# A change to a kernel

A Trainium2 kernel in raw Bass. Each change is traced through the code before it is run; then its result is given, and at the end why.

## The inputs

From the reference program:

~~~python
D_MODEL = 1024
BATCH = 1
SEQ = 256
DEPTH = 2
N_MIXERS = 2
N_MAMBA = (DEPTH + 1) // 2
N_MOBA = DEPTH // 2
SSM_EXPAND = 2
SSM_D_INNER = SSM_EXPAND * D_MODEL
SSM_HEAD_DIM = 64
SSM_HEADS = SSM_D_INNER // SSM_HEAD_DIM
SSM_GROUPS = 8
SSM_HEADS_PER_GROUP = SSM_HEADS // SSM_GROUPS
SSM_STATE = 128
SSM_CONV = 4
SSM_CHUNK = 256
SSM_CONV_DIM = SSM_D_INNER + 2 * SSM_GROUPS * SSM_STATE
SSM_IN_DIM = SSM_D_INNER + SSM_CONV_DIM + SSM_HEADS
ATTN_HEAD_DIM = 64
ATTN_HEADS = D_MODEL // ATTN_HEAD_DIM
MOBA_BLOCK = 256
MOBA_TOPK = 3
MOBA_Q_CHUNK = 16
ALIBI_MAX_BIAS = 8.0
D_FF = 2816
RMS_EPS = 1e-6
N_CONV_LAYERS = (DEPTH + N_MIXERS - 1) // N_MIXERS
N_NSA_LAYERS = DEPTH // N_MIXERS
CONV_WIDTH = 31
N_HEADS = 16
HEAD_DIM = 64
N_KV = 4
GROUP = N_HEADS // N_KV
ROT_DIM = HEAD_DIM // 4
ROPE_THETA = 500000.0
CMP_LEN = 32
CMP_STRIDE = 16
CMP_HIDDEN = 256
SEL_LEN = 64
SEL_TOPK = 16
WINDOW = 512
Q_BLOCK = 128
FFN_CONV_WIDTH = 3
EPS = 1e-6
PROJ_COLS = sum(PROJ_SIZES)
def setup_inputs(seed=0):
    out = dict(first_inputs(seed))
    for name, value in second_inputs(seed + 1).items():
        if name != "x":
            out[name + "_2"] = value
    return out
def setup_inputs(seed=0):
    import zlib
    import numpy as np
    out = dict(_drawn_inputs(seed))
    spreads = {}
    factors = {'ssm_conv_b': 6.036,
     'ssm_d': 4.882,
     'ssm_norm_w': 2.967,
     'conv_b_pw1_2': 3.838,
     'conv_ln_b_2': 4.021,
     'nsa_q_norm_2': 8.0,
     'nsa_kc_norm_2': 8.0,
     'nsa_ks_norm_2': 8.0,
     'nsa_kw_norm_2': 8.0,
     'nsa_pe_k_2': 8.0,
     'ffn_b_dw_2': 4.318}
    for name, (base, spread) in spreads.items():
        noise = np.random.default_rng([zlib.crc32(name.encode()), seed]).standard_normal(out[name].shape)
        drawn = base * np.exp(spread * noise) if base else spread * noise
        out[name] = __import__('jax').numpy.asarray(drawn.astype(out[name].dtype))
    for name, factor in factors.items():
        out[name] = (out[name] * factor).astype(out[name].dtype)
    return out
~~~

## The kernel

This version passes the check below. Parts that the changes do not touch are left out, as marked.

~~~python
from contextlib import ExitStack
import numpy as np
import concourse.bass as bass
from concourse import mybir
F32 = mybir.dt.float32
BF16 = mybir.dt.bfloat16
F32R = mybir.dt.float32r
ALU = mybir.AluOpType
ACT = mybir.ActivationFunctionType
AX_X = mybir.AxisListType.X
P = 128
L = 256
D = 1024
KD = D // P
# ... lines 15 to 17 left out
INNER = 2048
KI = INNER // P
SH = 32
GRP = 8
HPG = SH // GRP
AH = 16
HD = 64
NB = 3
NCMP = 15
EPS = 1e-6
TRI = L + P
SLOT = 2048
RING = 6
MRING = 3
GATE_SLOT = 8
MSLOTS = 12
NMOD = 6
MOD_ORDER = list(range(8)) + list(range(12, 24)) + list(range(8, 12)) + list(range(24, 72))
FOLD_AT = (2, 4, 7)
FSLOTS = 3 * PAIRS
LAYERS = [("ffn0", FSLOTS), ("ssm", 24 + 8), ("ffn1", FSLOTS), ("ffn2", FSLOTS), ("moba", 12 + 4),
          ("ffn3", FSLOTS), ("conf", 8 + 4), ("cffn0", FSLOTS), ("nsa", 10 + 4 + 4), ("cffn1", FSLOTS)]
AT_SLOT = {}
SLOTS = 0
for _name, _n in LAYERS:
    AT_SLOT[_name] = SLOTS
# ... lines 44 to 63 left out
def constants():
# ... lines 65 to 71 left out
    tri = [(s0 + i[:, None] <= t[None, :]).astype(np.float32) for s0 in (0, P)]
    put("tri", np.concatenate([tri[0], tri[1][:, P:]], 1))
    sq = np.concatenate([1 - tri[0], (1 - tri[1])[:, P:]], 1) * np.float32(-1e30)
# ... lines 75 to 101 left out
        self.eng, self.sem, self.n, self.off = eng, sem, 0, 0
    def link(self, ins, behind=0):
        ins.then_inc(self.sem, 1)
        self.n += 1
        self.eng.wait_ge(self.sem, self.n + self.off - behind)
def build(nc, x_in, c_in, vec_in, small_in, con_in, mod_in, w_in, out):
    with ExitStack() as ctx:
        def sb(name, shape, dt=F32):
            return ctx.enter_context(nc.sbuf_tensor(name, shape, dt))
        def sem(name):
            return ctx.enter_context(nc.semaphore(name))
        ring = sb("ring", [P, RING, SLOT])
        mring = sb("mring", [P, MRING, 2, D])
# ... lines 115 to 117 left out
        ones = sb("ones", [P, P])
# ... lines 119 to 122 left out
        H = sb("H", [P, KD, L])
        rstd = sb("rstd", [P, 2 * L])
# ... lines 125 to 130 left out
        ARENA = 24000
        arena_at = nc.sbuf_base
        arena = sb("arena", [P, ARENA])
        def part(at, *shape):
            n = int(np.prod(shape))
            assert at + n <= ARENA
            v = arena[:, at:at + n]
            if len(shape) == 2:
                return v.rearrange("p (a b) -> p a b", a=shape[0])
            if len(shape) == 3:
                return v.rearrange("p (a b c) -> p a b c", a=shape[0], b=shape[1])
            return v
        def rounded(name, at, *shape):
            assert at + int(np.prod(shape)) <= ARENA
            return nc.alloc_sbuf_tensor_at(name, [P, *shape], F32R, offset=arena_at + 4 * at)
        act_buf = part(0, 2, L)
        hid_hi = rounded("hid_hi", 2 * L, 4, L)
        hid_lo = rounded("hid_lo", 6 * L, 4, L)
        H_hi = rounded("H_hi", 10 * L, KD, L)
        H_lo = nc.alloc_sbuf_tensor_at("H_lo", [P, KD, L], F32R, offset=h_at)
        SPLIT_AT = [ARENA - 2 * SLOT * i for i in (1, 2, 3)]
        w_hi = [rounded(f"w_hi{i}", a, SLOT) for i, a in enumerate(SPLIT_AT)]
        w_lo = [rounded(f"w_lo{i}", a + SLOT, SLOT) for i, a in enumerate(SPLIT_AT)]
        Z = part(0, KI, L)
        XBC = part(KI * L, 2 * KI, L)
# ... lines 156 to 176 stand in the diff
        V = part(4096, 2, D)
        O = part(6144, KD, L)
        LAG = 3
        PBUF = LAG + 1
        def pairs_of(at, n):
            return part(at, n, 2, TRI)
        PT = pairs_of(8192, 2)
        nmax = part(8192 + 4 * TRI, PBUF, 2, 2)
        psum_ = part(8192 + 4 * TRI + 4 * PBUF, PBUF, 2, 2)
        HR = nc.alloc_sbuf_tensor_at("HR", [P, KD * L + 2 * L], F32, offset=h_at)
# ... lines 187 to 192 left out
        KS = part(10130, 2, L)
        KW = part(10642, 2, L)
        KC = part(11154, 2, L)
        VC = part(11666, 2, L)
# ... lines 197 to 217 left out
        taps = part(4864, TAPS, L)
        acc = ctx.enter_context(nc.psum_tensor("acc", [P, 4, 512], F32))
        up = ctx.enter_context(nc.psum_tensor("up", [P, 2, 512], F32))
        stat = ctx.enter_context(nc.psum_tensor("stat", [P, 512], F32))
# ... lines 222 to 229 stand in the diff
            return con[:, CON[name] + a:CON[name] + b]
        ident = cs("ident", 0, P)
        vec_landed, con_landed, small_landed, x_landed = (sem(s) for s in (
            "vec_landed", "con_landed", "small_landed", "x_landed"))
        slot_landed = [sem(f"slot_landed{i}") for i in range(RING)]
        mod_landed = [sem(f"mod_landed{i}") for i in range(MRING)]
        late_landed = [sem(f"late_landed{i}") for i in range(MRING)]
        slot_done = sem("slot_done")
        lead_ready = sem("lead_ready")
        sqz_used = sem("sqz_used")
# ... lines 240 to 242 left out
        mod_used = sem("mod_used")
# ... lines 244 to 250 left out
        sq_ready = sem("sq_ready")
# ... lines 252 to 257 left out
        pair_free = sem("pair_free")
# ... lines 259 to 268 left out
        misc_ready = sem("misc_ready")
        xt_ready = sem("xt_ready")
        misc_used = sem("misc_used")
        aux_v = sem("aux_v")
# ... lines 273 to 279 stand in the diff
        y_free = sem("y_free")
        score_ready = sem("score_ready")
        mask_done = sem("mask_done")
        max_ready = sem("max_ready")
# ... lines 284 to 324 left out
        def _(sp):
            sp.dma_start(cact[:, :], c_in).then_inc(c_landed, 16)
            sp.dma_start(vec[:, :], vec_in).then_inc(vec_landed, 16)
            def load_mod(n, m, wait):
                if wait is not None:
                    sp.wait_ge(mod_used, wait)
                sp.dma_start(mring[:, n % MRING, :, :], mod_in[m]).then_inc(mod_landed[n % MRING], 16)
# ... lines 332 to 334 left out
            sp.dma_start(con[:, :], con_in).then_inc(con_landed, 16)
            for n in range(MRING, GATE_SLOT):
                load_mod(n, n, n - MRING + 1)
            for j in range(RING):
                sp.dma_start(ring[:, j, :], w_in[j]).then_inc(slot_landed[j], 16)
            sp.dma_start(small[:, :], small_in).then_inc(small_landed, 16)
            with sp.Fori(1, SLOTS // RING) as it:
                for j in range(RING):
                    sp.wait_ge(slot_done, (it - 1) * RING + j + 1)
                    sp.dma_start(ring[:, j, :], w_in[it * RING + j]).then_inc(slot_landed[j], 16)
            sp.wait_ge(x_ready, XR["end"])
            sp.dma_start(out, X[:, :, :]).then_inc(out_stored, 16)
# ... lines 347 to 355 stand in the diff
                    pool.tensor_tensor(O_lo[:, j, :], O[:, j, :], O_hi[:, j, :].bitcast(F32), ALU.subtract).then_inc(h_ready, 1)
                units = list(units)
                per = len(units) // KD
                for u in range(len(units) + 1):
                    if u < len(units):
                        b = u % PBUF
                        pool.wait_ge(norm_ready, base["u"] + u + 1)
                        for tt, (c0, c1) in enumerate(((0, P), (P, TRI))):
                            ins = pool.tensor_tensor(Pb[b][:, :, c0:c1], Pb[b][:, :, c0:c1],
                                                     psum_[:, b, tt, :].unsqueeze(2).to_broadcast([P, 2, c1 - c0]),
                                                     ALU.mult)
                        ins.then_inc(p_ready, 1)
                    t = u - LAG - 3
                    if t >= 0 and (t + 1) % per == 0:
# ... lines 370 to 375 stand in the diff
                for tap in range(1, 31):
                    n = 30 * i + tap - 1
                    pool.wait_ge(tap_ready, 31 * i + tap + 1)
                    pool.tensor_tensor(CV[:, m, :], CV[:, m, :], taps[:, n % (TAPS - 1), :], ALU.add).then_inc(tap_added, 1)
# ... lines 380 to 382 left out
        def _(pe):
            state = dict(h=0, free=0, sq=0, misc=0, split=0, hid=0, rcp=0, presum=0, conv=0)
            mm = pe.matmul
            def landed(n, it=0):
                pe.wait_ge(slot_landed[n % RING], 16 * (n // RING + 1) + it * 16)
                return ring[:, n % RING, :]
            def sum_tiles(src, n, presum=True):
# ... lines 390 to 392 left out
                for m in range(n):
# ... lines 394 to 396 left out
                    if not presum or m:
                        pe.wait_ge(sq_ready, state["sq"])
# ... lines 399 to 482 left out
            def project_out(n0, src):
                for j in range(4):
                    w = landed(n0 + j)
                    for k in range(KD):
# ... lines 487 to 489 left out
                        for e in range(2):
                            ins = mm(acc[:, j, e * L:(e + 1) * L], w[:, k * L + e * P:k * L + (e + 1) * P],
                                     src[:, k, :], start=(k == 0 and e == 0), stop=(k == KD - 1),
                                     skip_group_check=True)
                    ins.then_inc(slot_done, 1)
            def misc_step(ins):
                ins.then_inc(misc_ready, 1)
                state["misc"] += 1
            def misc_wait():
                pe.wait_ge(misc_used, state["misc"])
            def ssm(n0):
                f0, s0 = state["free"], state["split"]
                pe.wait_ge(split_ready, s0 + 1)
                for k in range(KD):
                    state["h"] += 1
                    pe.wait_ge(h_ready, state["h"])
                    for tt in range(2):
                        dst, rows = misc[:, tt * SH:(tt + 1) * SH], slice(tt * P, (tt + 1) * P)
# ... lines 508 to 510 left out
                misc_step(ins)
                def pair_of(n, it=0):
                    pe.wait_ge(split_ready, s0 + n + 2 + it * RING)
                    if n >= 2:
                        pe.wait_ge(pair_free, f0 + n - 1 + it * RING)
                    for k in range(KD):
                        for e in range(2):
                            ins = three(up[:, n % 2, e * L:(e + 1) * L], buffer_of(n0, n % 2),
                                        slice(k * L + e * P, k * L + (e + 1) * P), H_hi_ssm[:, k, :], H_lo[:, k, :],
                                        start=(k == 0 and e == 0), stop=(k == KD - 1))
# ... lines 521 to 597 stand in the diff
                    for k in range(KI):
                        if m == 0:
                            state["h"] += 1
                            pe.wait_ge(h_ready, state["h"])
                        ins = three(acc_t(m), buffer_of(n0, 24 + m), slice(k * P, (k + 1) * P), Z_hi[:, k, :],
                                    Z_lo[:, k, :], start=(k == 0 and m % 2 == 0), stop=(k == KI - 1))
                    ins.then_inc(slot_done, 1)
                    if m == 0:
                        spread_root()
            def value_pairs(n0, count):
                for j in range(count):
                    pe.wait_ge(pair_free, state["free"] - 1)
                    w = landed(n0 + j)
                    for k in range(KD):
                        for tt in range(2):
                            ins = mm(up[:, state["free"] % 2, tt * L:(tt + 1) * L], H[:, k, tt * P:(tt + 1) * P],
                                     w[:, k * L:(k + 1) * L], start=(k == 0 and tt == 0), stop=(k == KD - 1),
                                     skip_group_check=True)
                    ins.then_inc(slot_done, 1)
                    state["free"] += 1
            def pairs(n0, count):
                for j in range(count):
                    if j >= 2:
                        pe.wait_ge(pair_free, state["free"] - 1)
                    pair(n0 + j, up[:, state["free"] % 2, :], H, first=(j == 0))
                    state["free"] += 1
            def attention(units, base, Pb, out=None):
# ... lines 625 to 627 left out
                for u in range(n + LAG + 1):
# ... lines 629 to 649 left out
                    if u >= LAG + 1:
# ... lines 651 to 655 left out
                        dst = [up[rows, a["tile"] % 2, 0:L] for e, rows in both]
# ... lines 657 to 702 left out
            def sum_tiles_plain(src):
                for i, m in enumerate(CONV_ORDER):
# ... lines 705 to 709 left out
                    ins = mm(stat[:, 0:L], ones[:, :], src[:, m, :], start=(i == 0), stop=(i == KD - 1),
                             skip_group_check=True)
# ... lines 712 to 717 left out
            def nsa(n0):
# ... lines 719 to 816 left out
                for tt in range(2):
                    for j in range(KD):
                        ins = mm(acc[:, tt, j * HD:(j + 1) * HD], Q[:, j, tt * P:(tt + 1) * P],
                                 kdiag[:, (j // 4) * HD:(j // 4 + 1) * HD], start=(j == 0), stop=True,
                                 skip_group_check=True)
# ... lines 822 to 857 left out
        def _(act):
            state = dict(x=0, h=0, xn=0, stat=0, free=0, hid=0, silu=0, dwc=0, misc=0, aux_v=0, mod=0)
            order = Chain(act, s_done)
            def root(width):
                state["stat"] += 1
                act.wait_ge(stat_ready, state["stat"])
                act.activation(rtok[:, :], stat[:, 0:2], ACT.Sqrt, scale=1.0 / width,
                               bias=eps[:, 0:1]).then_inc(root_ready, 1)
# ... lines 866 to 902 left out
            def ffn(n0, conv=False):
                high(n0, 2)
                def after(s, it):
# ... lines 906 to 918 left out
                    if f is not None:
                        act.wait_ge(pair_free, state["free"] + f + 1 + it * 4)
                        if f >= 2:
                            act.wait_ge(slot_done, n0 + 3 * (f // 2) - 1 + it * 6)
                        act.activation(hid_hi[:, f % 4, :], a, ACT.Copy).then_inc(hid_hi_ready, 1)
# ... lines 924 to 937 left out
            def ssm(n0):
                v, e, lnu, u = (soft[:, i].rearrange("p a h -> p (a h)") for i in range(4))
                f0, silu0 = state["free"], state["silu"]
                def lead(s):
                    act.wait_ge(slot_done, n0 + s + 1)
                    for t in range(2):
                        c = 2 * s + t
                        ins = act.activation(XBC[:, c, :], up[:, s % 2, t * L:(t + 1) * L], ACT.Identity,
                                             scale=v1("conv_w", 96 + c), bias=v1("conv_b", c))
                    ins.then_inc(lead_ready, 1)
                def silu(s):
                    act.wait_ge(pair_free, f0 + s + 1)
                    act.activation(XBC[:, 2 * s:2 * s + 2, :], XBC[:, 2 * s:2 * s + 2, :], ACT.Silu).then_inc(silu_ready, 1)
                aux_wait()
                act.activation(e, e, ACT.Exp).then_inc(aux_s, 1)
# ... lines 953 to 959 stand in the diff
                    else:
                        if s == 16:
                            silu(15)
                        act.wait_ge(slot_done, n0 + s + 1)
                        act.activation(Z[:, 2 * (s - 16):2 * (s - 16) + 2, :], up[:, s % 2, :].rearrange("p (a t) -> p a t", a=2),
                                       ACT.Silu).then_inc(pair_free, 1)
                    if s < 23:
# ... lines 967 to 988 stand in the diff
                for s in range(27, 32):
                    high(n0, s)
            def attention(units, base, Pb, out=None):
                n = len(list(units))
                per = n // KD
                def high_out(j):
                    act.wait_ge(o_taken, base["o"] + j + 1)
                    act.activation(O_hi[:, j, :], O[:, j, :], ACT.Copy).then_inc(ohi_ready, 1)
                for u in range(n + LAG):
                    if u >= LAG:
# ... lines 999 to 1002 left out
                        act.activation(PT[:, t % 2, :, :], acc[:, 2:4, 0:TRI], ACT.Copy).then_inc(pt_ready, 1)
                    if u < n:
                        act.wait_ge(max_ready, base["u"] + u + 1)
                        b = u % PBUF
                        for e in range(2):
                            for tt, (c0, c1) in enumerate(((0, P), (P, TRI))):
                                ins = act.activation(Pb[b][:, e, c0:c1], Pb[b][:, e, c0:c1], ACT.Exp,
                                                     bias=nmax[:, b, tt, e:e + 1], accum_out=psum_[:, b, tt, e:e + 1])
# ... lines 1011 to 1018 left out
            def evacuate(n, dst, scale=1.0):
                act.wait_ge(slot_done, n + 1)
# ... lines 1021 to 1023 left out
            def moba(n0):
                dst = [(Q[:, 2 * j:2 * j + 2, :], HD ** -0.5) for j in range(4)]
# ... lines 1026 to 1034 left out
            def conformer(n0):
                free0 = state["free"]
                todo = [(i, tap) for i in range(len(CONV_POOL)) for tap in range(31)]
                def products(count):
                    for i, tap in todo[:count]:
                        m, n = CONV_POOL[i], 30 * i + tap - 1
                        if tap == 0:
                            act.wait_ge(pair_free, free0 + m + 1)
                            act.activation(CV[:, m, :], UP[:, m, 0:L], ACT.Identity, scale=v1("w_dw", m),
                                           bias=v1("b_dw", m)).then_inc(tap_ready, 1)
# ... lines 1045 to 1050 left out
                for m in range(KD):
# ... lines 1052 to 1054 left out
                    act.activation(sgb[:, m % 2, :], up[:, state["free"] % 2, L:2 * L], ACT.Sigmoid,
                                   bias=v1("b_pw1", KD + m)).then_inc(silu_ready, 1)
# ... lines 1057 to 1066 left out
                for m in range(KD):
                    state["xn"] += 1
                    act.wait_ge(xn_ready, state["xn"])
                    act.activation(CV[:, m, :], CV[:, m, :], ACT.Silu, scale=v1("ln_g", m),
                                   bias=v1("ln_b", m)).then_inc(h_ready, 1)
                    state["h"] += 1
            def head_root(n):
                state["misc"] += 1
                act.wait_ge(misc_ready, state["misc"])
                act.activation(rstd[:, 0:n], misc[:, 0:n], ACT.Sqrt, scale=1.0 / HD,
                               bias=eps[:, 0:1]).then_inc(root_ready, 1)
            def nsa(n0):
# ... lines 1079 to 1082 left out
                dst = [Q[:, 2 * j:2 * j + 2, :] for j in range(4)] + [KS, KW, KC, VC]
                for j in range(8):
# ... lines 1085 to 1088 left out
                    if j == 6:
                        state["stat"] += 1
                        act.wait_ge(stat_ready, state["stat"])
                        act.activation(inv12, stat[:, 0:48], ACT.Sqrt, scale=1.0 / HD,
                                       bias=eps[:, 0:1]).then_inc(root_ready, 1)
# ... lines 1094 to 1154 left out
        def _(dve):
# ... lines 1156 to 1278 left out
            def ffn(n0, i=None, then=None, mod=None):
                low(n0, 2)
                links = 0 if i is None else 8
                def after(s, it):
                    f = hidden_tile(s)
                    if f is not None:
                        o, a = act_buf[:, f % 2, :], up[:, f % 2, 0:L]
                        if i is not None:
# ... lines 1287 to 1297 left out
                            dve.scalar_tensor_tensor(out=o[:, 2:L], in0=a[:, 0:L - 2], scalar=w[0], in1=o[:, 2:L],
                                                     op0=ALU.mult, op1=ALU.add).then_inc(dwc_ready, 1)
                        dve.wait_ge(silu_ready, state["silu"] + f + 1 + it * 4)
                        dve.tensor_tensor(o, o, up[:, f % 2, L:2 * L], ALU.mult).then_inc(pair_free, 1)
                    if s + 3 + 6 * (it if isinstance(it, int) else 0) < FSLOTS:
                        low(n0, s + 3, it)
                    if f is not None:
                        dve.wait_ge(hid_hi_ready, state["hid"] + f + 1 + it * 4)
                        dve.tensor_tensor(hid_lo[:, f % 4, :], o, hid_hi[:, f % 4, :].bitcast(F32),
                                          ALU.subtract).then_inc(hid_ready, 1)
# ... lines 1308 to 1327 left out
                update_ffn(n0, "gate" if i is None else "plain", then, square=i != 1)
            def misc_wait():
                state["misc"] += 1
                dve.wait_ge(misc_ready, state["misc"])
# ... lines 1332 to 1338 stand in the diff
                                       heads(v1("dt_bias", 0, SH)), ALU.add))
                dve.scalar_tensor_tensor(out=e, in0=v, scalar=-1.0, in1=v, op0=ALU.mult,
                                         op1=ALU.min).then_inc(aux_v, 1)
                dve.wait_ge(aux_s, 3)
                link(dve.tensor_scalar(u, e, 1.0, -1.0, ALU.add, ALU.add))
                link(dve.tensor_tensor(lnu, lnu, e, ALU.mult))
                link(dve.scalar_tensor_tensor(out=e, in0=u, scalar=0.0, in1=e, op0=ALU.is_equal, op1=ALU.mult))
                link(dve.tensor_scalar(u, u, 1e-30, None, ALU.max))
# ... lines 1347 to 1357 stand in the diff
                        for tap in range(1, 4):
                            for t in range(2):
                                c = 2 * s + t
                                o = XBC[:, c, tap:L]
                                ins = dve.scalar_tensor_tensor(out=o, in0=up[:, s % 2, t * L:(t + 1) * L - tap],
                                                               scalar=v1("conv_w", (3 - tap) * 32 + c), in1=o,
                                                               op0=ALU.mult, op1=ALU.add)
                                if tap == 3 and t == 1:
                                    ins.then_inc(pair_free, 1)
                                else:
                                    link(ins, behind=1)
                    else:
# ... lines 1370 to 1428 stand in the diff
                row = rstd[:, 0:L]
                link(dve.tensor_copy(row, stat[:, L:2 * L]))
                for m in range(KD):
                    if m % 2 == 0:
# ... lines 1433 to 1438 left out
                        dve.wait_ge(slot_done, n0 + 24 + m + 2)
# ... lines 1440 to 1507 left out
                    dve.scalar_tensor_tensor(out=UP[:, m, 30:30 + L], in0=up[:, state["free"] % 2, 0:L],
                                             scalar=v1("b_pw1", m), in1=sgb[:, m % 2, :], op0=ALU.add,
                                             op1=ALU.mult).then_inc(pair_free, 1)
# ... lines 1511 to 1716 left out
def kernel(x, c, norm_g, mod_w, mod_b, ffn_w_gate, ffn_w_up, ffn_w_down, ssm_w_in, ssm_conv_w, ssm_conv_b,
# ... lines 1718 to 1724 left out
    A = np.asarray
# ... lines 1726 to 1749 left out
    at = np.cumsum([0, 1024] + [256] * 6 + [48])
# ... lines 1751 to 1770 left out
    heads = [(j // 4 * 2 + half) * 4 + j % 4 for j in range(KD) for half in (0, 1)]
# ... lines 1772 to 1775 left out
        "ssm": wide(w_in[:, :, INNER:INNER + 4096]) + wide(w_in[:, :, :INNER]) + wide(ktiles(ssm_w_out[0]), P),
# ... lines 1777 to 1786 left out
    weights = np.stack([s for name, _ in LAYERS for s in stream[name]])
# ... lines 1788 to 1799 left out
~~~

## The check

Each version is built for the chip and then run in the instruction-level simulator with its race detector on. The run must end, and the outputs must be finite and agree with the reference within bounds. A version can fail by a data race, a semaphore race, a deadlock, NaN or inf, wrong values, a read of memory that it has not written, or a refusal by the build. The simulator fills memory that was never written with NaN and refuses most reads of bytes that still belong to an earlier tile.

## Change 1, to the kernel above

~~~diff
--- before.py
+++ after.py
@@ -156,21 +156,28 @@
         Z_lo = rounded("Z_lo", 0, KI, L)
         Z_hi = rounded("Z_hi", KI * L, KI, L)
         at = 3 * KI * L
-        tri_r = rounded("tri_r", at, TRI)
-        dta_hi = rounded("dta_hi", at + TRI, 2, SH)
-        dta_lo = rounded("dta_lo", at + TRI + 2 * SH, 2, SH)
-        dtT = part(at + TRI + 4 * SH, 4, SH)
-        acT = part(at + TRI + 8 * SH, 2, SH)
-        soft = part(at + TRI + 10 * SH, 4, 2, SH)
-        negA = part(at + TRI + 18 * SH, SH)
-        at += TRI + 19 * SH
+        cum_r = rounded("cum_r", at, TRI)
+        sel_r = rounded("sel_r", at + TRI, SH)
+        id_bf = nc.alloc_sbuf_tensor_at("id_bf", [P, P], BF16, offset=arena_at + 4 * (at + TRI + SH))
+        mask_bf = nc.alloc_sbuf_tensor_at("mask_bf", [P, P], BF16, offset=arena_at + 4 * (at + TRI + 3 * SH))
+        at += TRI + 5 * SH
+        dtT = part(at, 2, SH)
+        dta = part(at + 2 * SH, 2, 4 * SH)
+        nacT = part(at + 10 * SH, 2, SH)
+        soft = part(at + 12 * SH, 4, 2, SH)
+        negA = part(at + 20 * SH, SH)
+        at += 21 * SH
         H_hi_ssm = rounded("H_hi_ssm", at, KD, L)
         XT = part(at, 2, INNER)
         assert at + KD * L <= SPLIT_AT[1]
         dtw_hi = rounded("dtw_hi", 11200, KD, SH)
         dtw_lo = rounded("dtw_lo", 11456, KD, SH)
-        Wd = H.rearrange("p k t -> p (k t)")[:, 0:4 * TRI].rearrange("p (b t) -> p b t", b=4)
-        Yt = H.rearrange("p k t -> p (k t)")[:, 4 * TRI:4 * TRI + 2 * L].rearrange("p (b t) -> p b t", b=2)
+        WBUF = 3
+        Wd = part(at + 2 * INNER, WBUF, 2, TRI)
+        assert at + 2 * INNER + WBUF * 2 * TRI <= SPLIT_AT[0]
+        YBUF = 4
+        Yt = H[:, 0:YBUF, :]
+        sqz = H[:, YBUF:KD, :]
         Q = part(0, KD, L)
         K = part(2048, KD, L)
         QR = part(2048, KD, L)
@@ -222,8 +229,6 @@
         misc = ctx.enter_context(nc.psum_tensor("misc", [P, 512], F32))
         def acc_t(m):
             return acc[:, m // 2, (m % 2) * L:(m % 2 + 1) * L]
-        def sqz(m):
-            return rstd[:, (m % 2) * L:(m % 2 + 1) * L]
         def v1(name, col=0, n=1):
             return vec[:, VEC[name] + col:VEC[name] + col + n]
         def cs(name, a, b):
@@ -273,7 +278,11 @@
         aux_s = sem("aux_s")
         bc_ready = sem("bc_ready")
         cb_ready = sem("cb_ready")
-        seg_ready = sem("seg_ready")
+        sel_ready = sem("sel_ready")
+        cum_ready = sem("cum_ready")
+        xt_used = sem("xt_used")
+        zg_ready = sem("zg_ready")
+        sqz_ready = sem("sqz_ready")
         exp_ready = sem("exp_ready")
         w_ready = sem("w_ready")
         y_done = sem("y_done")
@@ -347,9 +356,10 @@
             sp.wait_ge(out_stored, 16)
         @block.gpsimd
         def _(pool):
-            for n in range(GATE_SLOT, NMOD * MSLOTS):
-                pool.wait_ge(mod_used, n - MRING + 1)
-                pool.dma_start(mring[:, n % MRING, :, :], mod_in[MOD_ORDER[n]]).then_inc(late_landed[n % MRING], 16)
+            def load_mods(n0, n1):
+                for n in range(n0, n1):
+                    pool.wait_ge(mod_used, n - MRING + 1)
+                    pool.dma_start(mring[:, n % MRING, :, :], mod_in[MOD_ORDER[n]]).then_inc(late_landed[n % MRING], 16)
             def attention(units, base, Pb, out=None):
                 def low(j):
                     pool.wait_ge(ohi_ready, base["o"] + j + 1)
@@ -370,6 +380,23 @@
                         low(t // per)
                 for j in range((len(units) - LAG - 2) // per, KD):
                     low(j)
+            def ssm(n0):
+                load_mods(GATE_SLOT, 2 * MSLOTS + MRING)
+                pool.wait_ge(con_landed, 16)
+                pool.wait_ge(slot_done, n0)
+                pool.tensor_tensor(sel_r[:, :], ident[:, 0:SH], ident[:, SH:2 * SH], ALU.add)
+                pool.tensor_copy(id_bf[:, :], ident)
+                pool.tensor_copy(mask_bf[:, :], cs("mask_sq", 0, P)).then_inc(sel_ready, 1)
+                load_mods(2 * MSLOTS + MRING, 2 * MSLOTS + 8 + MRING)
+                for m in range(KI):
+                    pool.wait_ge(y_free, m + 1)
+                    pool.tensor_tensor(Z[:, m, :], Z[:, m, :], Yt[:, m % YBUF, :], ALU.mult).then_inc(zg_ready, 1)
+                    pool.wait_ge(zg_ready, m + 1)
+                    if m >= KD - YBUF:
+                        pool.wait_ge(sqz_used, m - (KD - YBUF) + 1)
+                    pool.tensor_tensor(sqz[:, m % (KD - YBUF), :], Z[:, m, :], Z[:, m, :], ALU.mult).then_inc(sqz_ready, 1)
+            ssm(AT_SLOT["ssm"])
+            load_mods(2 * MSLOTS + 8 + MRING, NMOD * MSLOTS)
             attention(pairs_moba(), UNITS["moba"], Pb_moba)
             for i, m in enumerate(CONV_POOL):
                 pool.wait_ge(tap_ready, 31 * i + 1)
@@ -521,77 +548,81 @@
                     ins.then_inc(slot_done, 1)
                 for n in range(RING):
                     pair_of(n)
+                misc_wait()
+                tri0, tri1 = cs("tri", 0, L), cs("tri", L, TRI)
+                mm(misc[:, 0:SH], tri0[:, 0:P], dta[:, 0, 0:SH], start=True, stop=True, skip_group_check=True)
+                mm(misc[:, SH:2 * SH], tri0[:, P:L], dta[:, 0, 0:SH], start=True, stop=False, skip_group_check=True)
+                mm(misc[:, SH:2 * SH], tri1, dta[:, 1, 0:SH], start=False, stop=True, skip_group_check=True)
+                c0 = 2 * SH
+                mm(misc[:, c0:c0 + L], dta[:, 0, :], tri0, start=True, stop=False, skip_group_check=True)
+                mm(misc[:, c0 + P:c0 + L], dta[:, 1, :], tri1, start=False, stop=True, skip_group_check=True)
+                mm(misc[:, c0 + L:c0 + TRI], dta[:, 0, :], tri0[:, P:L], start=True, stop=False, skip_group_check=True)
+                misc_step(mm(misc[:, c0 + L:c0 + TRI], dta[:, 1, :], tri1, start=False, stop=True, skip_group_check=True))
                 with pe.Fori(0, 3) as it:
                     for n in range(RING, 2 * RING):
                         pair_of(n, it)
                 state["free"] += 24
                 state["split"] += 25
-                misc_wait()
-                tri0, tri1 = cs("tri", 0, L), cs("tri", L, TRI)
-                mm(misc[:, 0:SH], tri0[:, 0:P], dtT[:, 2, :], start=True, stop=True, skip_group_check=True)
-                mm(misc[:, SH:2 * SH], tri0[:, P:L], dtT[:, 2, :], start=True, stop=False, skip_group_check=True)
-                misc_step(mm(misc[:, SH:2 * SH], tri1, dtT[:, 3, :], start=False, stop=True,
-                             skip_group_check=True))
+                pe.wait_ge(sel_ready, 1)
+                pe.wait_ge(cum_ready, 1)
                 pe.wait_ge(pair_free, state["free"])
-                for j in range(8):
-                    if j >= 2:
-                        pe.wait_ge(pair_free, state["free"] - 1)
+                def transpose_x(n):
+                    if n >= 1:
+                        pe.wait_ge(xt_used, n)
                     for tt in range(2):
                         for e in range(2):
-                            ins = pe.transpose(up[:, j % 2, (2 * tt + e) * P:(2 * tt + e + 1) * P],
-                                               XBC[:, 2 * j + e, tt * P:(tt + 1) * P], ident)
+                            ins = pe.transpose(misc[:, (2 * tt + e) * P:(2 * tt + e + 1) * P],
+                                               XBC[:, 2 * n + e, tt * P:(tt + 1) * P], ident)
                     ins.then_inc(xt_ready, 1)
-                    state["free"] += 1
-                pe.wait_ge(pair_free, state["free"])
-                pe.wait_ge(aux_s, 4)
-                def y(h):
-                    pe.wait_ge(w_ready, h + 1)
-                    if h % 2 == 0 and h >= 4:
-                        pe.wait_ge(y_free, h // 2 - 1)
-                    dst = up[(h % 2) * HD:(h % 2 + 1) * HD, (h // 2) % 2, 0:L]
-                    mm(dst, XT[:, 0, h * HD:(h + 1) * HD], Wd[:, h % 4, 0:L], start=True, stop=False,
-                       skip_group_check=True)
-                    mm(dst[:, P:L], XT[:, 1, h * HD:(h + 1) * HD], Wd[:, h % 4, L:TRI], start=False, stop=True,
-                       skip_group_check=True).then_inc(y_done, 1)
-                for h in range(SH):
-                    g = h // HPG
-                    if h % HPG == 0:
-                        if g >= 2:
-                            pe.wait_ge(w_ready, HPG * (g - 1))
-                        Bg, Cg = XBC[:, KI + g, :], XBC[:, KI + GRP + g, :]
-                        mm(acc[:, 2 + g % 2, 0:L], Bg[:, 0:P], Cg, start=True, stop=True, skip_group_check=True)
-                        mm(acc[:, 2 + g % 2, L:TRI], Bg[:, P:L], Cg[:, P:L], start=False, stop=True,
-                           skip_group_check=True).then_inc(cb_ready, 1)
-                    if h >= 2:
-                        pe.wait_ge(seg_ready, h - 1)
-                    bc = acc[:, h % 2, :]
-                    mm(bc[:, 0:L], dta_hi[:, 0, h:h + 1].to_broadcast([P, P]), tri_r[:, 0:L], start=True, stop=False,
-                       skip_group_check=True)
-                    mm(bc[:, 0:L], dta_lo[:, 0, h:h + 1].to_broadcast([P, P]), tri_r[:, 0:L], start=False, stop=False,
-                       skip_group_check=True)
-                    mm(bc[:, P:L], dta_hi[:, 1, h:h + 1].to_broadcast([P, P]), tri_r[:, L:TRI], start=False,
-                       stop=False, skip_group_check=True)
-                    mm(bc[:, P:L], dta_lo[:, 1, h:h + 1].to_broadcast([P, P]), tri_r[:, L:TRI], start=False,
-                       stop=True, skip_group_check=True).then_inc(bc_ready, 1)
-                    if h >= 2:
-                        y(h - 2)
-                    if h >= 11 and h % 2:
-                        m = (h - 11) // 2
-                        state["sq"] += 1
-                        pe.wait_ge(sq_ready, state["sq"])
-                        for tt in range(2):
-                            ins = mm(stat[:, tt:tt + 1], sqz(m)[:, tt * P:(tt + 1) * P], ones[:, 0:1],
-                                     start=(m == 0 and tt == 0), stop=False, skip_group_check=True)
-                        ins.then_inc(sqz_used, 1)
-                y(SH - 2)
-                y(SH - 1)
-                for m in range((SH - 11 + 1) // 2, KI):
-                    state["sq"] += 1
-                    pe.wait_ge(sq_ready, state["sq"])
+                def y(j):
+                    pe.wait_ge(w_ready, j + 1)
+                    if j >= 2:
+                        pe.wait_ge(y_free, j - 1)
+                    dst = [up[e * HD:(e + 1) * HD, j % 2, 0:L] for e in range(2)]
+                    for e in range(2):
+                        h = 2 * j + e
+                        mm(dst[e], XT[:, 0, h * HD:(h + 1) * HD], Wd[:, j % WBUF, e, 0:L], start=True, stop=False,
+                           skip_group_check=True)
+                    for e in range(2):
+                        h = 2 * j + e
+                        ins = mm(dst[e][:, P:L], XT[:, 1, h * HD:(h + 1) * HD], Wd[:, j % WBUF, e, L:TRI], start=False,
+                                 stop=True, skip_group_check=True)
+                    ins.then_inc(y_done, 1)
+                SUM_LAG = 5
+                def square_sums(m):
+                    pe.wait_ge(sqz_ready, m + 1)
                     for tt in range(2):
-                        ins = mm(stat[:, tt:tt + 1], sqz(m)[:, tt * P:(tt + 1) * P], ones[:, 0:1], start=False,
-                                 stop=(m == KI - 1), skip_group_check=True)
+                        ins = mm(stat[:, tt:tt + 1], sqz[:, m % (KD - YBUF), tt * P:(tt + 1) * P], ones[:, 0:1],
+                                 start=(m == 0 and tt == 0), stop=(m == KI - 1), skip_group_check=True)
                     ins.then_inc(sqz_used if m < KI - 1 else stat_ready, 1)
+                for j in range(KI + 2):
+                    if j < KI:
+                        g = j // 2
+                        if j % 2 == 0:
+                            if g >= 2:
+                                pe.wait_ge(w_ready, 2 * (g - 1))
+                            Bg, Cg = XBC[:, KI + g, :], XBC[:, KI + GRP + g, :]
+                            mm(acc[:, 2 + g % 2, 0:L], Bg[:, 0:P], Cg, start=True, stop=True, skip_group_check=True)
+                            mm(acc[:, 2 + g % 2, L:TRI], Bg[:, P:L], Cg[:, P:L], start=False, stop=True,
+                               skip_group_check=True).then_inc(cb_ready, 1)
+                        for h in (2 * j, 2 * j + 1):
+                            if h >= 2:
+                                pe.wait_ge(exp_ready, h - 1)
+                            bc = acc[:, h % 2, 0:TRI]
+                            mm(bc, sel_r[:, h:h + 1].to_broadcast([P, P]), cum_r[:, :], start=True, stop=False,
+                               skip_group_check=True)
+                            for c in (0, L):
+                                ins = mm(bc[:, c:c + P], id_bf[:, :], mask_bf[:, :], start=False, stop=True,
+                                         skip_group_check=True)
+                            ins.then_inc(bc_ready, 1)
+                        if j % 2 == 0:
+                            transpose_x(j // 2)
+                    if j >= 2:
+                        y(j - 2)
+                    if j >= SUM_LAG:
+                        square_sums(j - SUM_LAG)
+                for m in range(KI + 2 - SUM_LAG, KI):
+                    square_sums(m)
                 for m in range(KD):
                     state["split"] += 1
                     pe.wait_ge(split_ready, state["split"])
@@ -953,7 +984,6 @@
                 act.activation(negA, v1("a_log", 0, SH), ACT.Exp).then_inc(aux_s, 1)
                 act.wait_ge(aux_s, 2)
                 act.activation(lnu, e, ACT.Ln, bias=ones[:, 0:1]).then_inc(aux_s, 1)
-                act.activation(tri_r[:, :], cs("tri", 0, TRI), ACT.Copy).then_inc(aux_s, 1)
                 for s in range(24):
                     if s < 16:
                         lead(s)
@@ -967,22 +997,29 @@
                         high(n0, s + 2)
                     if 1 <= s <= 15:
                         silu(s - 1)
-                state["free"] += 24 + 8
+                    if s == RING:
+                        act.wait_ge(misc_ready, 2)
+                        act.activation(cum_r[:, :], misc[:, 2 * SH:2 * SH + TRI], ACT.Copy).then_inc(aux_s, 1)
+                state["free"] += 24
                 state["silu"] += 16
-                def square(m):
-                    act.wait_ge(y_free, 0 + m + 1)
-                    if m >= 2:
-                        act.wait_ge(sqz_used, m - 1)
-                    act.activation(sqz(m), Z[:, m, :], ACT.Square).then_inc(sq_ready, 1)
+                def high_z(m):
+                    act.wait_ge(zg_ready, m + 1)
                     act.activation(Z_hi[:, m, :], Z[:, m, :], ACT.Copy, scale=v1("ssm_norm", m)).then_inc(zhi_ready, 1)
-                for h in range(SH):
-                    act.wait_ge(seg_ready, h + 1)
-                    act.activation(Wd[:, h % 4, :], Wd[:, h % 4, :], ACT.Exp).then_inc(exp_ready, 1)
-                    if h >= 6 and h % 2 == 0:
-                        square((h - 6) // 2)
-                for m in range(SH // 2 - 3, SH // 2):
-                    square(m)
-                act.wait_ge(y_done, SH)
+                act.wait_ge(cum_ready, 1)
+                for j in range(KI):
+                    if j >= WBUF:
+                        act.wait_ge(y_done, j - WBUF + 1)
+                    for e in range(2):
+                        h = 2 * j + e
+                        act.wait_ge(bc_ready, h + 1)
+                        act.activation(Wd[:, j % WBUF, e, 0:L], acc[:, h % 2, 0:L], ACT.Exp, bias=nacT[:, 0, h:h + 1])
+                        act.activation(Wd[:, j % WBUF, e, L:TRI], acc[:, h % 2, L:TRI], ACT.Exp,
+                                       bias=nacT[:, 1, h:h + 1]).then_inc(exp_ready, 1)
+                    if j >= 4:
+                        high_z(j - 4)
+                for m in range(KI - 4, KI):
+                    high_z(m)
+                act.wait_ge(y_done, KI)
                 high(n0, 25)
                 high(n0, 26)
                 root(INNER)
@@ -1332,7 +1369,7 @@
             def ssm(n0):
                 misc_wait()
                 v, e, lnu, u = (soft[:, i] for i in range(4))
-                dt, dta = dtT[:, 0:2, :], dtT[:, 2:4, :]
+                dt = dtT[:, :, :]
                 def heads(a):
                     return a.unsqueeze(1).to_broadcast([P, 2, SH])
                 link(dve.tensor_tensor(v, misc[:, 0:2 * SH].rearrange("p (a h) -> p a h", a=2),
@@ -1347,11 +1384,11 @@
                 link(dve.reciprocal(u, u))
                 link(dve.tensor_tensor(lnu, lnu, u, ALU.mult))
                 link(dve.tensor_tensor(lnu, lnu, e, ALU.add))
+                dt4 = dt.unsqueeze(2).to_broadcast([P, 2, 4, SH])
+                negA4 = negA.unsqueeze(1).unsqueeze(1).to_broadcast([P, 2, 4, SH])
                 link(dve.scalar_tensor_tensor(out=dt, in0=v, scalar=0.0, in1=lnu, op0=ALU.max, op1=ALU.add))
                 link(dve.tensor_scalar(negA, negA, -1.0, None, ALU.mult))
-                link(dve.tensor_tensor(dta, dt, heads(negA), ALU.mult))
-                link(dve.tensor_copy(dta_hi[:, :, :], dta))
-                dve.tensor_tensor(dta_lo[:, :, :], dta, dta_hi[:, :, :].bitcast(F32), ALU.subtract).then_inc(misc_used, 1)
+                dve.tensor_tensor(dta.rearrange("p a (r h) -> p a r h", r=4), dt4, negA4, ALU.mult).then_inc(misc_used, 1)
                 for s in range(24):
                     if s < 16:
                         dve.wait_ge(lead_ready, s + 1)
@@ -1370,59 +1407,51 @@
                         fold(2, s - 16)
                     if s + 2 <= 24:
                         low(n0, s + 2)
+                    if s == RING:
+                        misc_wait()
+                        dve.wait_ge(aux_s, 4)
+                        dve.tensor_scalar(nacT.rearrange("p a h -> p (a h)"), misc[:, 0:2 * SH], -1.0, None, ALU.mult)
+                        dve.tensor_tensor(cum_r[SH:2 * SH, :], misc[SH:2 * SH, 2 * SH:2 * SH + TRI],
+                                          cum_r[SH:2 * SH, :].bitcast(F32), ALU.subtract).then_inc(cum_ready, 1)
                 state["free"] += 24
                 state["silu"] += 16
-                misc_wait()
-                dve.tensor_copy(acT.rearrange("p a h -> p (a h)"), misc[:, 0:2 * SH]).then_inc(misc_used, 1)
-                dve.wait_ge(misc_used, 2)
-                dve.wait_ge(aux_s, 4)
                 state["aux_s"] += 1
-                for j in range(8):
-                    dve.wait_ge(xt_ready, j + 1)
+                def weights(j):
+                    dve.wait_ge(exp_ready, 2 * j + 2)
+                    if j % 2 == 0:
+                        dve.wait_ge(cb_ready, j // 2 + 1)
+                    cb = acc[:, 2 + (j // 2) % 2, 0:TRI].unsqueeze(1).to_broadcast([P, 2, TRI])
+                    dve.tensor_tensor(Wd[:, j % WBUF, :, :], Wd[:, j % WBUF, :, :], cb, ALU.mult).then_inc(w_ready, 1)
+                def scale_x(n):
+                    dve.wait_ge(xt_ready, n + 1)
                     dve.tensor_tensor(
-                        XT[:, :, j * L:(j + 1) * L].rearrange("p a (h c) -> p a h c", c=HD),
-                        up[:, j % 2, :].rearrange("p (a h c) -> p a h c", a=2, c=HD),
-                        dtT[:, 0:2, 4 * j:4 * j + 4].unsqueeze(3).to_broadcast([P, 2, 4, HD]),
-                        ALU.mult).then_inc(pair_free, 1)
-                state["free"] += 8
-                def weight(h):
-                    dve.wait_ge(exp_ready, h + 1)
-                    if h % HPG == 0:
-                        dve.wait_ge(cb_ready, h // HPG + 1)
-                    dve.tensor_tensor(Wd[:, h % 4, :], Wd[:, h % 4, :], acc[:, 2 + (h // HPG) % 2, 0:TRI],
-                                      ALU.mult).then_inc(w_ready, 1)
-                def gated(m):
-                    dve.wait_ge(y_done, 2 * m + 2)
-                    link(dve.scalar_tensor_tensor(out=Yt[:, m % 2, :], in0=XBC[:, m, :], scalar=v1("ssm_d", m),
-                                                  in1=up[:, m % 2, 0:L], op0=ALU.mult, op1=ALU.add))
-                    dve.tensor_tensor(Z[:, m, :], Z[:, m, :], Yt[:, m % 2, :], ALU.mult).then_inc(y_free, 1)
+                        XT[:, :, n * L:(n + 1) * L].rearrange("p a (h c) -> p a h c", c=HD),
+                        misc[:, :].rearrange("p (a h c) -> p a h c", a=2, c=HD),
+                        dtT[:, 0:2, 4 * n:4 * n + 4].unsqueeze(3).to_broadcast([P, 2, 4, HD]),
+                        ALU.mult).then_inc(xt_used, 1)
+                def skip(m):
+                    dve.wait_ge(y_done, m + 1)
+                    if m >= YBUF:
+                        dve.wait_ge(zg_ready, m - YBUF + 1)
+                    dve.scalar_tensor_tensor(out=Yt[:, m % YBUF, :], in0=XBC[:, m, :], scalar=v1("ssm_d", m),
+                                             in1=up[:, m % 2, 0:L], op0=ALU.mult, op1=ALU.add).then_inc(y_free, 1)
                 def low_z(m):
+                    dve.wait_ge(sqz_ready, m + 1)
                     dve.wait_ge(zhi_ready, m + 1)
                     dve.scalar_tensor_tensor(out=Z_lo[:, m, :], in0=Z[:, m, :], scalar=v1("ssm_norm", m),
                                              in1=Z_hi[:, m, :].bitcast(F32), op0=ALU.mult,
                                              op1=ALU.subtract).then_inc(h_ready, 1)
-                for h in range(SH):
-                    dve.wait_ge(bc_ready, h + 1)
-                    if h >= 4:
-                        dve.wait_ge(y_done, h - 3)
-                    dve.scalar_tensor_tensor(out=Wd[:, h % 4, 0:L], in0=acc[:, h % 2, 0:L], scalar=acT[:, 0, h:h + 1],
-                                             in1=cs("mask_sq", 0, L), op0=ALU.subtract, op1=ALU.add)
-                    dve.scalar_tensor_tensor(out=Wd[:, h % 4, L:TRI], in0=acc[:, h % 2, P:L],
-                                             scalar=acT[:, 1, h:h + 1], in1=cs("mask_sq", L, TRI), op0=ALU.subtract,
-                                             op1=ALU.add).then_inc(seg_ready, 1)
-                    if h >= 1:
-                        weight(h - 1)
-                    if h >= 5 and h % 2:
-                        gated((h - 5) // 2)
-                    if h >= 9 and h % 2:
-                        low_z((h - 9) // 2)
-                weight(SH - 1)
-                for m in (KI - 2, KI - 1):
-                    gated(m)
-                    low_z(m - 2)
-                low_z(KI - 2)
-                low_z(KI - 1)
-                state["sq"] += KI
+                for j in range(KI + 2):
+                    if j < KI:
+                        if j % 2 == 0:
+                            scale_x(j // 2)
+                        weights(j)
+                    if j >= 2:
+                        skip(j - 2)
+                    if j >= 5:
+                        low_z(j - 5)
+                for m in range(KI - 3, KI):
+                    low_z(m)
                 low(n0, 25)
                 low(n0, 26)
                 inverse_root()
~~~

### Trace

1. Hunks in order.
   - Arena: `cum_r`, `sel_r`, `id_bf`, `mask_bf`, wider `dta`, `nacT`; `Wd` moves to the arena; `Yt` stays in H and `sqz` goes into H.
   - Semaphores: `seg_ready` goes; `sel_ready`, `cum_ready`, `xt_used`, `zg_ready`, `sqz_ready` come.
   - Pool: mod loads are split, a constant build and gate/square loop are added.
   - PE: cumulative sums move after pair 5, x transposes go through `misc`, head pairs are processed per j.
   - ACT: Exp reads `acc` directly with bias `nacT`; `cum_r` copy at s == 6.
   - DVE: replicated `dta`, low part of `cum_r`, `weights`, `scale_x`, `skip`, `low_z`.

2. Space in words. `at` = 12288. `cum_r` 12288..12672, `sel_r` ..12704, `id_bf` (128 bf16 = 64 words) ..12768, `mask_bf` ..12832. `dtT` ..12896, `dta` ..13152, `nacT` ..13216, `soft` ..13472, `negA` ..13504. `H_hi_ssm` 13504..15552 is below 15808. `XT` 13504..17600, and `Wd` adds 2304 to reach exactly 19904 = `SPLIT_AT[0]`. Both asserts hold.

3. Does `Wd` hit split buffer 1 (15808..19904)? Its first writer waits `bc_ready`, which PE gives after all 24 pairs, so slot 23 is consumed. ACT refills with `high(n0, 25)` only after `act.wait_ge(y_done, KI)`; y now increments once per j, 16 in all. The body of `low` is not printed; by its role it reads the high part first.

4. Pool constants lie within old `w_hi[2]` (11712..13760). `pool.wait_ge(slot_done, n0)` puts them after the last ffn0 matmul. `ident` is covered by `con_landed`. The two bf16 copies are legal SBUF-to-SBUF Pool work. The sum gives ones in rows h and 32+h of column h.

5. Mod loads. `load_mods(8, 27)` ends at a wait for 24 uses, and MOD_ORDER's first 24 entries match the earlier folds. The second call ends at n = 34, a wait for 32, met by the eight `fold(2, s - 16)` calls. Neither waits on the y loop. The fold bodies are left out.

6. Cumulative sums in `misc`: columns 0:32, 32:64, 64:320, 320:448 of 512. Each start clears bits for the bank, not data, as the Trainium skill's "PSUM — Partial Sum Buffer" says. Every accumulating matmul directly follows its own start: 32:64, then 192:320, then 320:448. No start intervenes. Values are right, with row r*32+h carrying head h.

7. `misc` hand-over. PE waits `misc_used` 1 from the `dta` op, issued before the DVE loop. ACT at s = 6 waits `misc_ready` 2, copies, and makes `aux_s` 4. DVE waits 4, forms `nacT`, and overwrites partitions 32..63 with sum minus high. PE waits `cum_ready` before transposing over `misc`; ACT waits it before using `nacT`. Transpose n waits `xt_used` n. No two engines overlap there.

8. Operands of `dta`: free shape [2, 4, 32] on output and both inputs, three free dims, as in `XT`'s existing product. The preceding `link` calls wait for `dt` and `negA`.

9. Mask arithmetic. The f32r matmul writes `acc[:, h % 2, 0:384]` with start; identity times `mask_bf` adds to 0:128 and 256:384. Those are the two diagonal triangles, and 128:256 needs no mask. Hence exp(cum[t] - cum[s]) below the mask and exp(-1e30) = 0 above. Coarse bf16 rounding of -1e30 is harmless. High plus low keeps cum's precision.

10. Bank reuse. bc for h waits `exp_ready` h-1, so h-2 was read. cb group g waits `w_ready` 2(g-1): for g = 2, weights 0 and 1; for g = 7, 12 values. y(j) waits `y_free` j-1, so skip(j-2) has read `up[:, j % 2]`. The y halves use rows 0..63 and 64..127, whose quadrants are distinct, so e = 1's start does not clear e = 0's bits.

11. XT: does y(j) see it? `scale_x(j // 2)` stands before `weights(j)` on DVE. VectorE is strict FIFO per the Trainium skill's "TensorE: Matmul & The Clock Gate", and y waits the later op's `w_ready`. For early groups transpose_x(n) also waits `xt_used`. For y(14) at j = 16 the FIFO link alone carries it; a last-instruction increment after an unsignalled earlier one is also how `p_ready` covers both Pool products. FIFO issue alone is not a completion fence for a reader on the same engine, but here the reader waits on the later completion. This is a narrow place.

12. Y and Z chain. `skip(m)` for m >= 4 waits `zg_ready` m-3, freeing Yt slot m%4. Pool gates Z, waits its own `zg_ready`, squares after `sqz_used` m-3. `high_z` waits `zg_ready`, which is after skip(m) read XBC[m], the bytes Z_hi[m] overwrites. `low_z` waits both `sqz_ready` and `zhi_ready` before overwriting Z[m]. H_lo shares H, but y_done follows every pair matmul.

13. Deadlock by hand. j = 0: PE posts cb, bc 0, 1, transpose 0; DVE and ACT proceed. j = 3: ACT waits y_done 1 from PE j = 2, which needs exp 4 and w_ready 1. j = 5: PE sum 0 needs skip(0), at DVE j = 2. j = 9: pool square 8 needs `sqz_used` 5, square_sums(4) at PE j = 9, itself needing only square 4. Tails: sums 13..15, `low_z` 13..15, `high_z` 12..15. All meet.

14. Totals across layers. `pair_free` grows by 24 on PE, ACT and DVE alike. `sq_ready` loses 16 increments and both state advances. `misc_ready` stays 2. `misc_used` is now 1 where it was 2, since the `acT` copy went, while PE's state["misc"] is 2. A later PE `misc_wait()` would hang, but no call after this point is printed; nsa's `misc` lines are left out. This stays an open risk.

15. The stat sum starts at m = 0, tt = 0; column 1 then finds its bit clear and overwrites. m = 15 raises `stat_ready`, as before.

16. Weighing. No printed line produces a race, wrong value or cycle. The riskiest new access is PE reading XT[14..15], closed by `pe.wait_ge(w_ready, j + 1)` behind `scale_x`. The largest doubt is the missing `misc_used` increment, which could stop a later layer. The forecast is a pass, with a hang as the main alternative.

Verdict before the run: it passes the check (chance of passing: 64 in 100).

### Result

The version deadlocked.

~~~text
DeadlockException: Deadlock detected!
simulate(): machine quiescent with 41 timeline(s) still parked — deadlock:
  core 0 I-12005: parked on SemWait { wait: SyncWait { sync_type: semaphore, id: 148, ant_name: Some("misc_ready"), wait_mode: sem_ge_imm, wait_value: Some(4), wait_reg: None }, receive_overhead_ns: 7 }
  core 0 I-12702: parked on SemWait { wait: SyncWait { sync_type: semaphore, id: 116, ant_name: Some("slot_done"), wait_mode: sem_ge_reg, wait_value: None, wait_reg: Some("SP_tmp_138") }, receive_overhead_ns: 0 }
  core 0 I-5994: parked on SemWait { wait: SyncWait { sync_type: semaphore, id: 150, ant_name: Some("misc_used"), wait_mode: sem_ge_imm, wait_value: Some(2), wait_reg: None }, receive_overhead_ns: 12 }
[cut]
~~~

## Trying a fix

Step 14 found it: `I-5994` is parked on `misc_used` at 2, PE's count after two `misc_step` calls, while DVE gives only the `dta` increment. The wait for `misc_ready` 4 likely follows from it; the list is cut. The `nacT` read must give the second increment.

~~~diff
--- before.py
+++ after.py
@@ -1411,5 +1411,6 @@
                         misc_wait()
                         dve.wait_ge(aux_s, 4)
-                        dve.tensor_scalar(nacT.rearrange("p a h -> p (a h)"), misc[:, 0:2 * SH], -1.0, None, ALU.mult)
+                        dve.tensor_scalar(nacT.rearrange("p a h -> p (a h)"), misc[:, 0:2 * SH], -1.0, None,
+                                          ALU.mult).then_inc(misc_used, 1)
                         dve.tensor_tensor(cum_r[SH:2 * SH, :], misc[SH:2 * SH, 2 * SH:2 * SH + TRI],
                                           cum_r[SH:2 * SH, :].bitcast(F32), ALU.subtract).then_inc(cum_ready, 1)
~~~

The `nacT` operation runs once, after `misc_ready` 2, so `misc_used` reaches 2 and PE's later wait can pass. PE's earlier wait for 1 precedes that second increment. The later read of `misc` for `cum_r` is covered by `cum_ready`, and the transposes by `xt_used` and `w_ready`, so an early count exposes neither. The new risk is small; a value error or race that the deadlock hid is the main doubt. Chance of passing: 86 in 100.

The patched version passed the check.

The messages name neither the engine nor the line of `I-5994`. That it is a PE wait after the ssm block rests on the printed `misc_wait` and its count of 2, as the call itself is in left-out lines. The pass confirms that one more `misc_used` increment lets the run end; the patched version was not run on a chip. The patch cures the fault, adds no wait and gives up no part of the change. The count reaches 2 before the `cum_r` subtract has read `misc`, so that read rests on `cum_ready`. Another place is the subtract itself, with PE and ACT waiting for `misc_used` 2 in place of `cum_ready`.

## Why change 1 failed

The deciding rule comes from the code: `misc_step` adds one to `state["misc"]`, `misc_wait` waits for that total, so each step that a later `misc_wait` counts needs one `misc_used` increment. Before the change the `dta_lo` subtract and the `acT` copy each gave one. A chip would hang too (not run): the Trainium skill's "Debugging Trainium Hangs" lists unsatisfiable semaphore waits as a cause.

The trace in hindsight. Step 14 had the deficit but left it an open risk because no later call was printed, and step 16 forecast a pass. The printed ACT helper `head_root` waits for `misc_ready` at its next `state["misc"]` and reads `misc[:, 0:n]` with scale `1.0 / HD`, a head norm that the printed lines of the ssm block never call. So `misc` is likely written again in a later layer, and PE's `misc_wait` exists to guard such reuse. Step 13's "All meet" holds only inside the ssm block.

Step 11 leaned on issue order and on the `p_ready` pattern for `XT[14..15]`. The skill pages call the VectorE queue strict FIFO, but the comparison with Pool proves nothing about VectorE. The patched version keeps those lines and passed the check, which settles nothing about the chip.

To carry over. When a change moves the completion signal of a shared buffer's last reader to a new semaphore, recount the old semaphore against every running counter that still advances. A deficit at the end of the block is a likely hang wherever a printed helper shows the buffer used again.
